# Splitting the first weight load of the third expert pair into two halves, with the matching load-semaphore counts

A Trainium2 kernel in raw Bass, reviewed for correctness before it was run.

## The reference

~~~python
import math
import jax, jax.numpy as jnp
from jax import lax
import numpy as np
D_MODEL = 1024
BATCH = 1
SEQ = 256
DEPTH = 1
DA_HEADS = 4
DA_HEAD_DIM = 64
DA_WIDTH = DA_HEADS * 2 * DA_HEAD_DIM
SB_HEADS = 8
SB_HEAD_DIM = 64
SB_WIDTH = SB_HEADS * SB_HEAD_DIM
ROPE_THETA = 10000.0
Q_BLOCK = 128
IN_SIZES = (DA_WIDTH, DA_WIDTH, DA_WIDTH, SB_WIDTH, SB_WIDTH, SB_WIDTH, D_MODEL, D_MODEL)
IN_WIDTH = 3 * DA_WIDTH + 3 * SB_WIDTH + 2 * D_MODEL
N_EXPERTS = 32
TOP_K = 4
D_FF = D_MODEL
SWIGLU_LIMIT = 7.0
SWIGLU_ALPHA = 1.702
MOE_BLOCK = 256
NORM_EPS = 1e-5
kernel_name = "hybrid_diffattn_stickbreak_moe"
def rms_norm(x, g):
    xf = x.astype(jnp.float32)
    y = xf * lax.rsqrt(jnp.mean(xf * xf, axis=-1, keepdims=True) + NORM_EPS)
    return (y * g.astype(jnp.float32)).astype(x.dtype)
def rope_tables(seq, dim):
    inv = 1.0 / (ROPE_THETA ** (jnp.arange(0, dim, 2, dtype=jnp.float32) / dim))
    ang = jnp.arange(seq, dtype=jnp.float32)[:, None] * inv[None, :]
    return jnp.cos(ang), jnp.sin(ang)
def apply_rope(x, cos, sin):
    xf = x.astype(jnp.float32)
    x1, x2 = jnp.split(xf, 2, axis=-1)
    c = cos[None, :, None, :]
    s = sin[None, :, None, :]
    return jnp.concatenate([x1 * c - x2 * s, x2 * c + x1 * s], axis=-1).astype(x.dtype)
def to_blocks(t):
    b, s = t.shape[:2]
    return jnp.moveaxis(t.reshape(b, s // Q_BLOCK, Q_BLOCK, *t.shape[2:]), 1, 0)
def from_blocks(t):
    t = jnp.moveaxis(t, 0, 1)
    return t.reshape(t.shape[0], t.shape[1] * t.shape[2], *t.shape[3:])
def diff_attention(q, k, v, lam, lambda_init, subln_g):
    b, s = q.shape[:2]
    nb = s // Q_BLOCK
    scale = DA_HEAD_DIM ** -0.5
    k_pos = jnp.arange(s)
    def block(args):
        qb, i = args
        q_pos = i * Q_BLOCK + jnp.arange(Q_BLOCK)
        sc = jnp.einsum('bqhd,bkhd->bhqk', qb, k, preferred_element_type=jnp.float32) * scale
        mask = k_pos[None, :] <= q_pos[:, None]
        p = jax.nn.softmax(jnp.where(mask, sc, -jnp.inf), axis=-1)
        p = p.reshape(b, DA_HEADS, 2, Q_BLOCK, s)
        w = p[:, :, 0] - lam * p[:, :, 1]
        return jnp.einsum('bhqk,bkhe->bqhe', w.astype(v.dtype), v)
    o = from_blocks(lax.map(block, (to_blocks(q), jnp.arange(nb))))
    o = rms_norm(o, subln_g) * (1.0 - lambda_init)
    return o.reshape(b, s, DA_WIDTH)
def stick_breaking_attention(q, k, v):
    b, s = q.shape[:2]
    nb = s // Q_BLOCK
    scale = SB_HEAD_DIM ** -0.5
    k_pos = jnp.arange(s)
    def block(args):
        qb, i = args
        q_pos = i * Q_BLOCK + jnp.arange(Q_BLOCK)
        z = jnp.einsum('bqhd,bkhd->bhqk', qb, k, preferred_element_type=jnp.float32) * scale
        mask = k_pos[None, :] < q_pos[:, None]
        log_1m = jnp.where(mask, jax.nn.log_sigmoid(-z), 0.0)
        suffix = lax.cumsum(log_1m, axis=3, reverse=True) - log_1m
        a = jnp.where(mask, jnp.exp(jax.nn.log_sigmoid(z) + suffix), 0.0)
        return jnp.einsum('bhqk,bkhd->bqhd', a.astype(v.dtype), v)
    o = from_blocks(lax.map(block, (to_blocks(q), jnp.arange(nb))))
    return o.reshape(b, s, SB_WIDTH)
def moe_ffn(h, w_router, b_router, w_gate, b_gate, w_up, b_up, w_down, b_down):
    n, d = h.shape
    logits = (h @ w_router + b_router).astype(jnp.float32)
    top_val, top_idx = lax.top_k(logits, TOP_K)
    gates = jax.nn.softmax(top_val, axis=-1).astype(h.dtype)
    m = n * TOP_K
    flat_e = top_idx.reshape(m)
    flat_tok = jnp.arange(m, dtype=jnp.int32) // TOP_K
    flat_g = gates.reshape(m)
    order = jnp.argsort(flat_e)
    sorted_e = flat_e[order]
    counts = jnp.bincount(flat_e, length=N_EXPERTS)
    padded = (counts + MOE_BLOCK - 1) // MOE_BLOCK * MOE_BLOCK
    starts = jnp.cumsum(counts) - counts
    pad_ends = jnp.cumsum(padded)
    pad_starts = pad_ends - padded
    dest = pad_starts[sorted_e] + jnp.arange(m, dtype=jnp.int32) - starts[sorted_e]
    n_blocks = (m + MOE_BLOCK - 1) // MOE_BLOCK + N_EXPERTS
    p_rows = n_blocks * MOE_BLOCK
    row_tok = jnp.zeros((p_rows,), jnp.int32).at[dest].set(flat_tok[order])
    row_gate = jnp.zeros((p_rows,), h.dtype).at[dest].set(flat_g[order])
    blk_e = jnp.minimum(
        jnp.searchsorted(pad_ends, jnp.arange(n_blocks, dtype=jnp.int32) * MOE_BLOCK, side='right'),
        N_EXPERTS - 1)
    xs = h[row_tok].reshape(n_blocks, MOE_BLOCK, d)
    def expert_block(args):
        xb, e = args
        g = xb @ w_gate[e] + b_gate[e]
        u = xb @ w_up[e] + b_up[e]
        g = jnp.minimum(g, SWIGLU_LIMIT)
        u = jnp.clip(u, -SWIGLU_LIMIT, SWIGLU_LIMIT)
        glu = g * jax.nn.sigmoid(SWIGLU_ALPHA * g)
        return ((u + 1.0) * glu) @ w_down[e] + b_down[e]
    out = lax.map(expert_block, (xs, blk_e)).reshape(p_rows, d)
    return jnp.zeros_like(h).at[row_tok].add(out * row_gate[:, None])
def setup_inputs(seed: int = 0) -> dict:
    key = jax.random.key(seed)
    ks = jax.random.split(key, 24)
    f32 = jnp.float32
    L, D, E, F = DEPTH, D_MODEL, N_EXPERTS, D_FF
    def nrm(k, shape, scale):
        return jax.random.normal(k, shape, f32) * scale
    return {
        "x": nrm(ks[0], (BATCH, SEQ, D), 1.0),
        "norm_mix_g": 1.0 + nrm(ks[1], (L, D), 0.01),
        "w_in": nrm(ks[2], (L, D, IN_WIDTH), D ** -0.5),
        "lambda_q1": nrm(ks[3], (L, DA_HEAD_DIM), 0.1),
        "lambda_k1": nrm(ks[4], (L, DA_HEAD_DIM), 0.1),
        "lambda_q2": nrm(ks[5], (L, DA_HEAD_DIM), 0.1),
        "lambda_k2": nrm(ks[6], (L, DA_HEAD_DIM), 0.1),
        "da_subln_g": 1.0 + nrm(ks[7], (L, 2 * DA_HEAD_DIM), 0.01),
        "w_da_out": nrm(ks[8], (L, DA_WIDTH, D), DA_WIDTH ** -0.5),
        "w_sb_out": nrm(ks[9], (L, SB_WIDTH, D), SB_WIDTH ** -0.5),
        "w_o": nrm(ks[10], (L, D, D), D ** -0.5),
        "norm_ffn_g": 1.0 + nrm(ks[11], (L, D), 0.01),
        "w_router": nrm(ks[12], (L, D, E), D ** -0.5),
        "b_router": nrm(ks[13], (L, E), 0.01),
        "w_gate": nrm(ks[14], (L, E, D, F), D ** -0.5),
        "b_gate": nrm(ks[15], (L, E, F), 0.01),
        "w_up": nrm(ks[16], (L, E, D, F), D ** -0.5),
        "b_up": nrm(ks[17], (L, E, F), 0.01),
        "w_down": nrm(ks[18], (L, E, F, D), F ** -0.5),
        "b_down": nrm(ks[19], (L, E, D), 0.01),
        "norm_final_g": 1.0 + nrm(ks[20], (D,), 0.01),
    }
def reference(x, norm_mix_g, w_in, lambda_q1, lambda_k1, lambda_q2, lambda_k2, da_subln_g,
              w_da_out, w_sb_out, w_o, norm_ffn_g, w_router, b_router, w_gate, b_gate,
              w_up, b_up, w_down, b_down, norm_final_g):
    b, s, d = x.shape
    cos, sin = rope_tables(s, DA_HEAD_DIM)
    split_points = np.cumsum(IN_SIZES)[:-1].tolist()
    for l in range(DEPTH):
        lambda_init = 0.8 - 0.6 * math.exp(-0.3 * l)
        h = rms_norm(x, norm_mix_g[l])
        proj = h @ w_in[l]
        qa, ka, va, qb, kb, vb, ga, gb = jnp.split(proj, split_points, axis=-1)
        qa = apply_rope(qa.reshape(b, s, 2 * DA_HEADS, DA_HEAD_DIM), cos, sin)
        ka = apply_rope(ka.reshape(b, s, 2 * DA_HEADS, DA_HEAD_DIM), cos, sin)
        va = va.reshape(b, s, DA_HEADS, 2 * DA_HEAD_DIM)
        lam = (jnp.exp(jnp.sum(lambda_q1[l].astype(jnp.float32) * lambda_k1[l].astype(jnp.float32)))
               - jnp.exp(jnp.sum(lambda_q2[l].astype(jnp.float32) * lambda_k2[l].astype(jnp.float32)))
               + lambda_init)
        ya = diff_attention(qa, ka, va, lam, lambda_init, da_subln_g[l]) @ w_da_out[l]
        yb = stick_breaking_attention(qb.reshape(b, s, SB_HEADS, SB_HEAD_DIM),
                                      kb.reshape(b, s, SB_HEADS, SB_HEAD_DIM),
                                      vb.reshape(b, s, SB_HEADS, SB_HEAD_DIM)) @ w_sb_out[l]
        mix = jax.nn.sigmoid(ga) * ya + jax.nn.sigmoid(gb) * yb
        x = x + mix @ w_o[l]
        h = rms_norm(x, norm_ffn_g[l]).reshape(b * s, d)
        y = moe_ffn(h, w_router[l], b_router[l], w_gate[l], b_gate[l], w_up[l], b_up[l],
                    w_down[l], b_down[l])
        x = x + y.reshape(b, s, d)
    return rms_norm(x, norm_final_g)
_drawn_inputs = setup_inputs
def setup_inputs(seed=0):
    import zlib
    import numpy as np
    out = dict(_drawn_inputs(seed))
    spreads = {}
    factors = {'lambda_q2': 25.781,
     'da_subln_g': 3.667,
     'b_gate': 21.592,
     'b_up': 31.649,
     'b_down': 51.857,
     'norm_final_g': 200.0,
     'norm_ffn_g': 3.603,
     'b_router': 2.703}
    for name, (base, spread) in spreads.items():
        noise = np.random.default_rng([zlib.crc32(name.encode()), seed]).standard_normal(out[name].shape)
        drawn = base * np.exp(spread * noise) if base else spread * noise
        out[name] = __import__('jax').numpy.asarray(drawn.astype(out[name].dtype))
    for name, factor in factors.items():
        out[name] = (out[name] * factor).astype(out[name].dtype)
    return out
~~~

## The kernel before

This version passed the check below.

Parts that the change does not touch are left out, as marked.

~~~python
from contextlib import ExitStack
import numpy as np
import concourse.bass as bass
import concourse.mybir as mybir
from concourse.alu_op_type import AluOpType as ALU
F32 = mybir.dt.float32
BF16 = mybir.dt.bfloat16
I32 = mybir.dt.int32
ACT = mybir.ActivationFunctionType
AX = mybir.AxisListType
P = 128
T = 256
NT = T // P
D = 1024
KC = D // P
HD = 64
HEADS = 8
DA_HEADS = 4
W512 = 512
E = 32
FF = 1024
TOP_K = 4
SLOTS = T // 4
ROUNDS = T // SLOTS
PAIRS = E // 2
PAIRS_PER_ITER = 2
ITERS = PAIRS // PAIRS_PER_ITER
SLOTS_AT_ALL = 12
SLOT_COLS = 4096
HEAD_RING = 8
HEAD_LOADS = 14
LOADS_PER_PAIR = 12
LOADS_PER_ITER = PAIRS_PER_ITER * LOADS_PER_PAIR
ROWS2 = 2 * D
FIRST_COLS = T + W512
NEXT = E + 2
BQ = FF // (P // E)
NORM_EPS = 1e-5
LAMBDA_INIT = 0.2
LIMIT = 7.0
ALPHA = 1.702
Q_SCALE = HD ** -0.5
MASKED = -1e30
TAKEN = 3e38
BLOCKS = 3 * P
C_ID, C_ROPE, C_IOTA, C_TRI, C_ONE, C_MDA, C_MSB, C_KEEP = 0, 128, 640, 704, 832, 960, 1216, 1344
C_SU, C_ONEP, C_E3 = 1344, 1472, 1600
C_END = C_E3 + NEXT
def constants():
# ... lines 50 to 58 left out
    for k, table in enumerate((np.cos(ang), np.sin(ang))):
        c[:, C_ROPE + k * T:C_ROPE + (k + 1) * T] = np.tile(table.T, (P // (HD // 2), 1))
# ... lines 61 to 74 left out
STEP_OF_SLOT = [QB, KB, VB, QA, KA, VA, GA0, GA1, GB0, GB1]
STEP_SLOT = {QB: 0, KB: 1, VB: 2, QA: 3, KA: 4, VA: 5, GA0: 6, GA1: 7, GB0: 8, GB1: 9}
STEP_COLS = {QA: 0, KA: 512, VA: 1024, QB: 1536, KB: 2048, VB: 2560, GA0: 3072, GA1: 3584, GB0: 4096, GB1: 4608}
DVE_STEPS_PER_ITER = 6
SC_PER_PAIR = 4
SC_AHEAD = SC_PER_PAIR - 1
SLOT_OF = [6, 7, 0, 8, 1, 9, 2, 3, 10, 4, 5, 11]
assert sorted(SLOT_OF) == list(range(SLOTS_AT_ALL))
UNITS = LOADS_PER_PAIR // 2
START_FILL = 8
HALVED = 5
def build(nc, x_d, first_d, lam_q1, lam_k1, lam_q2, lam_k2, subln_g, norm_ffn_g, w_router, b_router, b_gate, b_up,
          b_down4, norm_final_g, head_d, experts_d, const_d, out_d):
    ctx = ExitStack()
    with ctx:
        def sb(name, cols, dt=F32):
            return ctx.enter_context(nc.sbuf_tensor(name, [P, cols], dt))
        def sem(name):
            return ctx.enter_context(nc.semaphore(name))
        ring = sb("ring", SLOTS_AT_ALL * SLOT_COLS)
        def whole(s):
            at = SLOT_OF.index(s)
            return ring[:, at * SLOT_COLS:(at + 1) * SLOT_COLS]
        def unit(m):
            return ring[:, 2 * m * SLOT_COLS:2 * (m + 1) * SLOT_COLS]
        def slot(s, rows, cols):
            return whole(s).rearrange("p (c n) -> p c n", c=rows)
# ... lines 102 to 131 left out
        assert SLOT_OF.index(4) == SLOT_OF.index(10) + 1
        first = ring[:, SLOT_OF.index(10) * SLOT_COLS:SLOT_OF.index(10) * SLOT_COLS + KC + KC * FIRST_COLS]
        g_mix = first[:, 0:KC]
        first_c = first[:, KC:KC + KC * FIRST_COLS].rearrange("p (c n) -> p c n", c=KC)
# ... lines 136 to 210 left out
        ps = ctx.enter_context(nc.psum_tensor("ps", [P, 8 * W512], F32))
# ... lines 212 to 215 left out
        Y_B = 4
        slot_loaded = [sem(f"slot_loaded{s}") for s in range(SLOTS_AT_ALL)]
        unit_loaded = [sem(f"unit_loaded{m}") for m in range(UNITS)]
        ld_first, last_rows = [sem(f"ld_first{c}") for c in range(KC)], sem("last_rows")
        load_used = sem("load_used")
        early_rows, first_rows_used = sem("early_rows"), sem("first_rows_used")
        early_half = [sem(f"early_half{p}") for p in range(HALVED)]
# ... lines 223 to 263 left out
        def rounds_after_first(engine, body, before=None, resume=None):
            engine.wait_ge(nr_ready, 1)
            rounds = engine.value_load(nr_i[0:1, 0:1], min_val=1, max_val=ROUNDS)
            with engine.If(rounds > 1):
                if resume:
                    resume()
                with engine.Fori(1, rounds) as r:
                    if before:
                        before(r)
                    with engine.Fori(0, ITERS) as i:
                        body(i, r * ITERS + i)
            return rounds
        block = ctx.enter_context(nc.Block())
        @block.sync
        def _(sp_):
            def load_first():
                for c in range(KC):
                    lo = KC + c * FIRST_COLS if c else 0
                    hi = KC + (c + 1) * FIRST_COLS
                    sp_.dma_start(first[:, lo:hi], first_d[:, lo:hi]).then_inc(ld_first[c], 16)
            def small_loads():
                sp_.dma_start(cst2, const_d[:, C_TRI:C_KEEP]).then_inc(ld_const, 16)
                sp_.dma_start(rope_t, const_d[:, C_ROPE:C_ROPE + 2 * T]).then_inc(ld_const, 16)
                sp_.dma_start(iota, const_d[:, C_IOTA:C_IOTA + SLOTS]).then_inc(ld_const, 16)
                sp_.dma_start(r_w[:, 2304:2304 + C_END - C_KEEP], const_d[:, C_KEEP:C_END]).then_inc(ld_const2, 16)
                for w, b in enumerate((b_gate, b_up)):
                    sp_.dma_start(braw[:, w, :], b.rearrange("e (q n) -> (e q) n", n=BQ)).then_inc(ld_bias, 16)
                for k, v in enumerate((lam_q1, lam_k1, lam_q2, lam_k2)):
                    sp_.dma_start(lam_in[:, k * HD:(k + 1) * HD], v[0].partition_broadcast(P)).then_inc(ld_lam, 16)
                sp_.dma_start(g_ffn[:, :], norm_ffn_g).then_inc(ld_gffn, 16)
                sp_.dma_start(g_sub[:, :], subln_g[0].rearrange("(p c) -> p c", c=1)).then_inc(ld_gsub, 16)
            def later_loads():
                sp_.dma_start(br[:, :], b_router[0].partition_broadcast(P)).then_inc(ld_router, 16)
                sp_.dma_start(wr3, w_router.rearrange("(c p) e -> p c e", c=KC)).then_inc(ld_router, 16)
                sp_.wait_ge(bias_parts, 5)
                for k in range(3):
                    for q in range(P // E):
                        sp_.dma_start(bias3[k * E:(k + 1) * E, :, q * BQ:(q + 1) * BQ],
                                      bpart[k][q:P:P // E, :, :]).then_inc(ld_bias3, 16)
            load_first()
            for n in (1, 2, 3, 5, 6, 7, 8, 4, *range(9, HEAD_LOADS)):
                if n == 2:
                    small_loads()
                if n == 7:
                    for a in range(NT):
                        sp_.dma_start(x3[:, a, :], x_d[a * P:(a + 1) * P, :]).then_inc(ld_x[a], 16)
                if n == 4:
                    sp_.wait_ge(step_done, QB + 1)
                if n == HEAD_RING + 1:
                    later_loads()
                if n > HEAD_RING:
                    sp_.wait_ge(step_done, STEP_OF_SLOT[n - HEAD_RING] + 1)
                sp_.dma_start(whole(n % HEAD_RING), head_v[n - 1]).then_inc(slot_loaded[n % HEAD_RING], 16)
            def load_half(row, p):
                m, odd = divmod(p, 2)
                cols = slice(odd * SLOT_COLS, (odd + 1) * SLOT_COLS)
                sp_.dma_start(whole(SLOT_OF[p]), experts_v[row][:, cols]
                              ).then_inc(unit_loaded[m] if odd else slot_loaded[SLOT_OF[p]], 16)
            def load_columns(row, p, lo, hi, loaded):
                at = (p % 2) * SLOT_COLS
                sp_.dma_start(whole(SLOT_OF[p])[:, lo:hi], experts_v[row][:, at + lo:at + hi]).then_inc(loaded, 16)
            def load_unit(row, m):
                sp_.dma_start(unit(m), experts_v[bass.ds(row, 1)].rearrange("k p n -> (k p) n")
                              ).then_inc(unit_loaded[m], 16)
            def load_last(row):
                p = LOADS_PER_PAIR - 1
                for c, loaded in enumerate((last_rows, unit_loaded[UNITS - 1])):
                    cols = slice(c * (SLOT_COLS // 2), (c + 1) * (SLOT_COLS // 2))
                    from_cols = slice((2 + c) * (SLOT_COLS // 2), (3 + c) * (SLOT_COLS // 2))
                    sp_.dma_start(whole(SLOT_OF[p])[:, cols], experts_v[row][:, from_cols]).then_inc(loaded, 16)
            def load_iteration(i, it, closing=False):
                for q in range(PAIRS_PER_ITER):
                    if i is None and q == 0:
                        continue
                    n = it * PAIRS_PER_ITER + q
                    for m in range(UNITS):
                        row = ((0 if i is None else i) * PAIRS_PER_ITER + q) * UNITS + m
                        if not (closing or i is None):
                            sp_.wait_ge(load_used, n * LOADS_PER_PAIR + 2 * m + 2)
                            load_unit(row, m)
                            continue
                        for p in (2 * m, 2 * m + 1):
                            if i is None and p < HALVED:
                                sp_.wait_ge(first_rows_used, p + 1)
                                load_columns(row, p, 0, SLOT_COLS // 2, early_half[p])
                                sp_.wait_ge(load_used, n * LOADS_PER_PAIR + p + 1)
                                load_columns(row, p, SLOT_COLS // 2, SLOT_COLS,
                                             unit_loaded[m] if p % 2 else slot_loaded[SLOT_OF[p]])
                                continue
                            sp_.wait_ge(load_used, n * LOADS_PER_PAIR + p + 1)
                            if n == PAIRS - 1 and p == LOADS_PER_PAIR - 1:
                                load_last(row)
                            else:
                                load_half(row, p)
            slot_free = {6: (step_done, GA0 + 1), 7: (step_done, GA1 + 1), 8: (da_read, HEADS), 9: (tro, 1),
                         0: (step_done, GB0 + 1), 1: (step_done, GB1 + 1), 2: (yb_done, 4), 3: (ya_done, 4),
                         10: (mix_ready, 4), 4: (wo_done, 2), 5: (wo_done, 4), 11: (wo_done, 4)}
            for p in range(LOADS_PER_PAIR - 1):
                sp_.wait_ge(*slot_free[SLOT_OF[p]])
                load_half(p // 2, p)
                if SLOT_OF[p] == 10:
                    load_columns(UNITS - 1, LOADS_PER_PAIR - 1, SLOT_COLS // 2, SLOT_COLS, early_rows)
            sp_.wait_ge(*slot_free[SLOT_OF[LOADS_PER_PAIR - 1]])
            load_columns(UNITS - 1, LOADS_PER_PAIR - 1, 0, SLOT_COLS // 2, unit_loaded[UNITS - 1])
            sp_.wait_ge(rt_done, 2)
            sp_.dma_start(bd4, b_down4).then_inc(ld_bd4, 16)
            load_iteration(None, 0)
            with sp_.Fori(1, ITERS - 1) as i:
                load_iteration(i, i)
            load_iteration(ITERS - 1, ITERS - 1, closing=True)
            rounds = rounds_after_first(sp_, load_iteration)
            sp_.wait_ge(ht_done, rounds * (2 * PAIRS))
            sp_.dma_start(gfin, norm_final_g.partition_broadcast(P)).then_inc(ld_gfin, 16)
            for a in range(NT):
                for half in range(2):
                    cols = slice(half * W512, (half + 1) * W512)
                    sp_.wait_ge((fin_done0, fin_done)[a], half + 1)
                    sp_.dma_start(out_d[a * P:(a + 1) * P, cols], x3[:, a, cols]).then_inc(stored, 16)
            sp_.wait_ge(stored, 16 * 2 * NT)
        @block.gpsimd
        def _(pool):
            nc.gpsimd.memset(eps, NORM_EPS)
            nc.gpsimd.memset(ones, 1.0)
            nc.gpsimd.memset(ones_row, 1.0).then_inc(zeroed, 1)
            pool.wait_ge(h_ready, 2)
            pool.wait_ge(ld_const2, 16)
            stage = r_w[:, 2304:2304 + C_END - C_KEEP]
            nc.gpsimd.tensor_copy(su_b[:, :], stage[:, C_SU - C_KEEP:C_SU - C_KEEP + P])
            nc.gpsimd.tensor_copy(one_b[:, :], stage[:, C_ONEP - C_KEEP:C_ONEP - C_KEEP + P])
            nc.gpsimd.tensor_copy(e3_b[:, :], stage[:, C_E3 - C_KEEP:C_END - C_KEEP]).then_inc(const_cast, 1)
            own = Steps(pool, bias_parts)
            pool.wait_ge(ld_bias, 16 * 2)
            own.step(nc.gpsimd.tensor_copy(bpart[0], braw))
            for k in (1, 2):
                own.settle()
                own.step(nc.gpsimd.tensor_tensor(braw, braw, bpart[k - 1], ALU.subtract))
                own.settle()
                own.step(nc.gpsimd.tensor_copy(bpart[k], braw))
            assert own.n == 5
            pool.wait_ge(ld_gfin, 16)
            for half in range(2):
                cols = slice(half * W512, (half + 1) * W512)
                pool.wait_ge(y_added, half + 1)
                nc.gpsimd.tensor_tensor(xg[:, cols], x3[:, 0, cols], gfin[:, cols], ALU.mult).then_inc(fin_g, 1)
        @block.scalar
        def _(act):
            own = Steps(act, act_own)
            act.dma_start(ident, const_d[:, C_ID:C_ID + P]).then_inc(ld_id, 16)
            def root(a, b):
                return nc.scalar.activation(std[:, a:b], ssq[:, a:b], ACT.Sqrt, scale=1.0 / D, bias=eps)
            act.wait_ge(zeroed, 1)
            nc.scalar.activation(table_junk, ones_row, ACT.Sqrt)
            for b in range(2):
                for c in range(4 * b, 4 * b + 4):
                    act.wait_ge(ld_first[c], 16)
                nc.scalar.activation(squares[:, 4 * b:4 * b + 4, :], x_in[:, 4 * b:4 * b + 4, :],
                                     ACT.Square).then_inc(squared, 1)
            act.wait_ge(sum_spread, 1)
# ... lines 422 to 523 left out
            nc.scalar.copy(gates_T, bank(5)[:, 0:P]).then_inc(gates_T_ready, 1)
            def expert_iteration(i, it):
                for q in range(PAIRS_PER_ITER):
                    n = it * PAIRS_PER_ITER + q
                    first, second = pair_bank(q), pair_bank(q + 1)
                    act.wait_ge(g_clipped, n + 1)
# ... lines 530 to 536 left out
                    for b in range(2):
                        if b == 0:
                            act.wait_ge(down_done, n + 1)
                        else:
                            act.wait_ge(load_used, it * LOADS_PER_ITER + LOADS_PER_PAIR * (q + 2))
                        nc.scalar.copy(o_s[:, b * W512:(b + 1) * W512], bank(first + b)).then_inc(o_ready, 1)
            with act.Fori(0, ITERS) as i:
                expert_iteration(i, i)
            rounds_after_first(act, expert_iteration)
# ... lines 546 to 563 left out
        def _(dve):
# ... lines 565 to 847 left out
            for r in range(ROUNDS):
                own.step(nc.vector.tensor_scalar(nrd[:, r:r + 1], rt[:, 10:11], float(SLOTS * r) if r else -1.0, None,
                                                 ALU.is_gt))
            own.settle()
# ... lines 852 to 854 left out
            base = own.n
            def expert_iteration(i, it, closing=False):
                steps = Steps(dve, dve_own, it * DVE_STEPS_PER_ITER + base)
                for q in range(PAIRS_PER_ITER):
                    n = it * PAIRS_PER_ITER + q
                    pair = i * PAIRS_PER_ITER + q
                    first, second = pair_bank(q), pair_bank(q + 1)
                    dve.wait_ge(load_used, it * LOADS_PER_ITER + LOADS_PER_PAIR * (q + 1) + 4)
                    nc.vector.tensor_scalar(g_s, bank(first, 2), LIMIT, None, ALU.min).then_inc(g_clipped, 1)
                    for k in range(2):
# ... lines 865 to 874 left out
                    for half in range(2):
                        cols = slice(half * W512, (half + 1) * W512)
                        if half == 0:
                            dve.wait_ge(up_half, n + 1)
                        else:
                            dve.wait_ge(load_used, it * LOADS_PER_ITER + LOADS_PER_PAIR * (q + 1) + 8)
                        steps.step(nc.vector.tensor_scalar(u_s[:, cols], bank(second + half), LIMIT, -LIMIT, ALU.min,
                                                           ALU.max))
                        steps.settle()
                        nc.vector.scalar_tensor_tensor(out=g_s[:, cols], in0=u_s[:, cols], scalar=1.0, in1=g_s[:, cols],
                                                       op0=ALU.add, op1=ALU.mult).then_inc(act_ready, 1)
                    if not (closing and q == PAIRS_PER_ITER - 1):
                        gathered(n + 2, first)
                assert steps.n == DVE_STEPS_PER_ITER
            with dve.Fori(0, ITERS - 1) as i:
                expert_iteration(i, i)
            expert_iteration(ITERS - 1, ITERS - 1, closing=True)
            def next_round(r):
                nc.vector.tensor_scalar(rkx, rkx, -float(SLOTS), None, ALU.add).then_inc(rank_moved, 1)
# ... lines 894 to 912 left out
            for a in range(NT):
# ... lines 914 to 916 left out
                if a == 0:
                    continue
                for half in range(2):
                    cols = slice(half * W512, (half + 1) * W512)
# ... lines 921 to 923 left out
        def _(pe):
            mm = nc.tensor.matmul
            def wait_slot(n):
                pe.wait_ge(slot_loaded[n % HEAD_RING], 16 * (n // HEAD_RING + (1 if n % HEAD_RING else 0)))
            def project(i, halfway=None):
                n = STEP_SLOT[i]
# ... lines 930 to 934 left out
                if i in (VB, VA):
                    for a in range(NT):
                        for c in range(KC):
                            last = mm(bank(b + a), hT[:, c, a * P:(a + 1) * P], w[:, c, :], start=c == 0, stop=c == KC - 1)
                else:
                    for j in range(4):
                        if halfway and j == 2:
                            halfway()
                        for c in range(KC):
                            if i == KB and j == 0 and c % 4 == 0:
                                pe.wait_ge(h_ready, c // 4 + 1)
                            wj, h = w[:, c, j * P:(j + 1) * P], hT[:, c, :]
# ... lines 947 to 949 left out
            def spread_sum():
                pe.wait_ge(zeroed, 1)
                pe.wait_ge(summed, 1)
                mm(bank(0)[:, 0:T], ones, sums[0], start=True, stop=True).then_inc(sum_spread, 1)
            def project_first():
                for c in range(KC):
# ... lines 956 to 962 left out
            def stick_scores(g):
                for hh in (0, 2):
                    pair = [(2 * g + hh // 2, slice(j * HD, (j + 1) * HD), bank(4 + hh + j)) for j in range(2)]
                    for c, rows, z in pair:
                        mm(z[:, 0:T], kbT[rows, c, 0:P], qbT[rows, c, :], start=True, stop=True)
                    for c, rows, z in pair:
                        mm(z[:, T:BLOCKS], kbT[rows, c, P:T], qbT[rows, c, P:T], start=True, stop=True).then_inc(sb_z, 1)
            def stick_sums(g):
                pe.wait_ge(sb_sp, g + 1)
                for hh in range(4):
                    b = bank(4 + hh)
                    mm(b[:, 0:BLOCKS], tri_neg, sp[:, hh, :], start=True, stop=False)
                    mm(b[:, P:T], one_neg, sp[:, hh, T:BLOCKS], start=False, stop=True).then_inc(sb_r, 1)
            def stick_values(g):
                pe.wait_ge(sb_a, g + 1)
                for hh in (0, 2):
                    pair = [(j, 4 * g + j, bank(4)[j % 2 * HD:(j % 2 + 1) * HD, (j // 2) * T:(j // 2 + 1) * T])
                            for j in (hh, hh + 1)]
                    for j, h, o in pair:
                        mm(o, vb3[:, 0, h * HD:(h + 1) * HD], zb[:, j, 0:T], start=True, stop=False)
                    for j, h, o in pair:
                        last = mm(o[:, P:T], vb3[:, 1, h * HD:(h + 1) * HD], zb[:, j, T:BLOCKS], start=False,
                                  stop=True)
                last.then_inc(sb_o, 1)
            pe.wait_ge(zeroed, 1)
            for _ in range(START_FILL):
                mm(bank(1)[:, 0:P], ones, ones, start=True, stop=True)
            project_first()
            project(KB)
# ... lines 992 to 1006 left out
            def diff_scores(g):
                if g == 0:
                    pe.wait_ge(sb_ev, 2)
                else:
                    pe.wait_ge(da_read, 4)
                heads = [(slice(h * (HD // 2), (h + 1) * (HD // 2)), bank(4 + (4 * g + h + 1) % 4)) for h in range(4)]
                for keys, cols, queries in ((slice(0, P), slice(0, P), slice(0, P)),
                                            (slice(0, T), slice(P, BLOCKS), slice(P, T))):
                    for w in range(2):
                        for rows, s in heads:
                            last = mm(s[:, cols], qaT[rows, 2 * g + w, queries], kaT[rows, 2 * g + w, keys],
                                      start=w == 0, stop=w == 1)
                            if cols.start and w == 1:
                                last.then_inc(da_s, 1)
            project(GB0, halfway=lambda: diff_scores(0))
            pe.wait_ge(ld_id, 16)
            diff_scores(1)
            def transpose_weights(hd):
                pe.wait_ge(da_w, hd + 1)
                if hd >= 2:
                    pe.wait_ge(da_wt, hd - 1)
                else:
                    pe.wait_ge(da_read, HEADS)
                for k in range(3):
# ... lines 1031 to 1036 left out
            def head_values(hd):
# ... lines 1038 to 1040 left out
                v = va3[:, :, hd * P:(hd + 1) * P]
                mm(o[:, 0:P], w[:, 0:P], v[:, 0], start=True, stop=True)
                mm(o[:, P:T], w[:, P:T], v[:, 0], start=True, stop=False)
                mm(o[:, P:T], w[:, T:BLOCKS], v[:, 1], start=False, stop=True).then_inc(da_o, 1)
            project(GB1, halfway=first_weights)
            pe.wait_ge(evac[VA], 1)
# ... lines 1047 to 1063 left out
            def project_out(n, first_bank, heads, done):
                w = slot(n % HEAD_RING, 4, D)
                for j in range(KC):
# ... lines 1067 to 1069 left out
                    if j % 2:
                        last.then_inc(done, 1)
                    if n == 10 and j == 5:
                        transpose_outputs()
            project_out(10, 0, obT, yb_done)
# ... lines 1075 to 1123 left out
            for j in range(KC):
                last = second_tokens(j, 2, 1, T, W512)
                if j == 1:
                    pe.wait_ge(mask_ready, 1)
                    mm(bank(5)[:, 0:E], su_b[:, :], mask_b[:, 0, :], start=True, stop=True).then_inc(rk_first, 1)
                if j == 3:
                    router_transposes_quarter(0)
# ... lines 1131 to 1136 left out
            def fill(n):
                for _ in range(n):
                    mm(bank(6), su_b[0:3 * E, :], bias3[0:3 * E, 0, 0:W512], start=True, stop=True)
            pe.wait_ge(ld_bias3, 16 * 12)
            fill(2)
# ... lines 1142 to 1147 left out
            pe.wait_ge(mask_ready, 2)
            mm(r[:, E:2 * E], one_b[:, :], mask_b[:, 0, :], start=True, stop=False).then_inc(load_used, LOADS_PER_PAIR)
            mm(r[:, E:2 * E], su_b[:, :], mask_b[:, 1, :], start=False, stop=True)
            mm(r[:, 2 * E:3 * E], one_b[:, :], mask_b[:, 0, :], start=True, stop=False)
            mm(r[:, 2 * E:3 * E], one_b[:, :], mask_b[:, 1, :], start=False, stop=True).then_inc(rk_done, 1)
            def gather(banks, chunks):
                for c in chunks:
                    for a in range(NT):
                        last = mm(bank(banks + c // 4)[:, (c % 4) * P:(c % 4 + 1) * P], x3[:, a, c * P:(c + 1) * P],
                                  s_sel[:, a, :], start=a == 0, stop=a == NT - 1)
                    if c % 4 == 3:
                        last.then_inc(gat_done, 1)
                return last
            def biases(n, which, banks):
                for half in range(2):
                    mm(bank(banks + half), oh[n % 2][0:3 * E, :], bias3[0:3 * E, which, half * W512:(half + 1) * W512],
                       start=True, stop=False, skip_group_check=True)
            pe.wait_ge(oh_ready, 1)
            biases(0, 0, pair_bank(0))
            fill(2)
            def gather_part(b, lo, hi, done):
                for c in range(lo, hi):
                    for a in range(NT):
                        last = mm(bank(pair_bank(1) + b)[:, (c % 4) * P:(c % 4 + 1) * P], x3[:, a, c * P:(c + 1) * P],
                                  s_sel[:, a, :], start=a == 0, stop=a == NT - 1)
                last.then_inc(done, 1)
            pe.wait_ge(sel_ready, 1)
            gather_part(0, 0, 2, gat_first)
            gather_part(1, 2, 4, gat_done)
            def spread_gates():
                pe.wait_ge(g4_ready, 1)
                nc.tensor.transpose(bank(5)[:, 0:P], gs_r[:, 0:P], ident).then_inc(g4_done, 1)
            def start_y():
                pe.wait_ge(gates_T_ready, 1)
                pe.wait_ge(ld_bd4, 16)
                for r in range(4):
                    rows = slice(r * E, (r + 1) * E)
                    last = mm(bank(Y_B + r), gates_T[rows, :], bd4[rows, :], start=True, stop=True)
                last.then_inc(sc_done, SC_AHEAD)
            def expert_iteration(i, it, opening=False, closing=False):
                for q in range(PAIRS_PER_ITER):
                    n = it * PAIRS_PER_ITER + q
                    first_pair, last_pair = opening and q == 0, closing and q == PAIRS_PER_ITER - 1
                    first, second = pair_bank(q), pair_bank(q + 1)
                    def loaded(m):
                        s = SLOT_OF[m]
                        if opening and q == 1 and m < HALVED:
                            pe.wait_ge(early_half[m], 16)
                        if first_pair and m == LOADS_PER_PAIR - 1:
                            pe.wait_ge(early_rows, 16)
                        if m % 2 == 0 and (opening or closing):
                            before = len(range(s or HEAD_RING, HEAD_LOADS, HEAD_RING)) if s < HEAD_RING else 0
                            pe.wait_ge(slot_loaded[s], (before + (1 if opening else 3) + q) * 16)
                        elif last_pair and m == LOADS_PER_PAIR - 1:
                            pe.wait_ge(last_rows, 16)
                        else:
                            pe.wait_ge(unit_loaded[m // 2], (n + 1) * 16)
                        return whole(s).rearrange("p (c k n) -> p c k n", k=2, c=2)
                    def gate_or_up(which, banks):
                        if which == 1 or not first_pair:
                            biases(q, which, banks)
                        for m in range(4):
                            w = loaded(4 * which + m)
                            if which == 0 and m == 2 and first_pair:
                                pe.wait_ge(xT_first, 1)
                                gather_part(0, 4, 6, gat_mid)
                                gather_part(1, 6, KC, gat_done)
                                spread_gates()
                            if which == 0 and m == 3 and first_pair:
                                start_y()
                            if which == 0 and first_pair:
                                pe.wait_ge(*((xT_first, 1), (xT_ready, 1), (xT_mid, 1), (xT_ready, 2))[m])
                            elif which == 0 and m % 2 == 0:
                                pe.wait_ge(xT_ready, n * 2 + 1 + m // 2)
                            by_half = which == 1 and m == 3
                            for c, half in (((0, 0), (1, 0), (0, 1), (1, 1)) if by_half else
                                            ((0, 0), (0, 1), (1, 0), (1, 1))):
                                for k in range(2):
                                    rows = slice(k * SLOTS, (k + 1) * SLOTS)
                                    last = mm(bank(banks + half)[rows, :], xT[:, 2 * m + c, rows],
                                              w[:, c, k, half * W512:(half + 1) * W512], start=False,
                                              stop=m == 3 and c == 1, skip_group_check=True)
                                if by_half and (c, half) == (1, 0):
                                    last.then_inc(up_half, 1)
                                if first_pair and 4 * which + m < HALVED and (c, half) == (0, 1):
                                    last.then_inc(first_rows_used, 1)
                            last.then_inc(load_used, 1)
                            if which == 1 and m == 1:
                                transpose_gates()
                    def transpose_gates():
                        pe.wait_ge(gs_ready, n + 1)
                        for a in range(NT):
                            last = nc.tensor.transpose(bank(first)[:, a * P:(a + 1) * P], gs[:, a, :], ident)
                        last.then_inc(gt_done, 1)
                    pe.wait_ge(oh_ready, n + 1)
                    def gather_next():
                        pe.wait_ge(sel_ready, n + 2)
                        gather(first, range(KC))
                    gate_or_up(0, first)
                    gate_or_up(1, second)
                    pe.wait_ge(gt_ready, n + 1)
                    if q == 1 and not last_pair:
                        gather_next()
                    def transpose_hidden(b):
                        pe.wait_ge(act_ready, n * 2 + b + 1)
                        for c in range(4 * b, 4 * b + 4):
                            last = nc.tensor.transpose(bank(second + b)[:, (c % 4) * P:(c % 4 + 1) * P],
                                                       g_s[:, c * P:(c + 1) * P], ident)
                        last.then_inc(ht_done, 1)
                    transpose_hidden(0)
                    if q == 1 and not last_pair:
                        pe.wait_ge(xT_ready, n * 2 + 4)
                    def down(w, m, half, c):
                        for k in range(2):
                            rows = slice(k * SLOTS, (k + 1) * SLOTS)
                            last = mm(bank(first + half)[rows, :], hTm[:, 2 * m + c, rows],
                                      w[:, c, k, half * W512:(half + 1) * W512], start=m == 0 and c == 0,
                                      stop=m == 3 and c == 1, skip_group_check=True)
                        return last
                    def scatter(a, half):
                        if a == 0:
                            pe.wait_ge(o_ready, n * 2 + half + 1)
                        mm(bank(Y_B + 2 * a + half), g_T[:, a * P:(a + 1) * P], o_s[:, half * W512:(half + 1) * W512],
                           start=False, stop=True, skip_group_check=True).then_inc(sc_done, 1)
                    for m in range(3):
                        w = loaded(8 + m)
                        pe.wait_ge(hT_ready, n * 2 + m // 2 + 1)
                        for c in range(2):
                            for half in range(2):
                                last = down(w, m, half, c)
                        last.then_inc(load_used, 1)
                        if m == 0:
                            transpose_hidden(1)
                    w = loaded(11)
                    if last_pair:
                        down(w, 3, 0, 0)
                        down(w, 3, 1, 0)
                        pe.wait_ge(unit_loaded[UNITS - 1], (n + 1) * 16)
                        down(w, 3, 0, 1).then_inc(down_done, 1)
                        down(w, 3, 1, 1).then_inc(load_used, 1)
                    else:
                        for c in range(2):
                            last = down(w, 3, 0, c)
                        last.then_inc(down_done, 1)
                        for c in range(2):
                            last = down(w, 3, 1, c)
                        last.then_inc(load_used, 1)
                    for a in range(NT):
                        for half in range(2):
                            scatter(a, half)
                    if q == 0:
                        gather_next()
            expert_iteration(0, 0, opening=True)
            with pe.Fori(1, ITERS - 1) as i:
                expert_iteration(i, i)
            expert_iteration(ITERS - 1, ITERS - 1, closing=True)
            def gather_again():
                pe.wait_ge(sel_ready, PAIRS + 1)
# ... lines 1306 to 1309 left out
_PLAIN = ["lambda_q1", "lambda_k1", "lambda_q2", "lambda_k2", "da_subln_g"]
def by_partition(w, cols):
    return np.ascontiguousarray(w[:, cols].reshape(-1, P, cols.stop - cols.start).transpose(1, 0, 2)).reshape(P, -1)
def head_weights(a):
    out = np.empty((HEAD_LOADS, P, SLOT_COLS), np.float32)
    for n, step in enumerate(STEP_OF_SLOT):
        c0 = STEP_COLS[step]
# ... lines 1317 to 1322 left out
    for half in range(2):
        out[12 + half] = by_partition(a["w_o"], slice(half * W512, (half + 1) * W512))
    return out[1:].reshape((HEAD_LOADS - 1) * P, SLOT_COLS)
def first_operands(a):
    x_cols = by_partition(a["x"].reshape(T, D).T, slice(0, T)).reshape(P, KC, T)
# ... lines 1328 to 1330 left out
def expert_weights(a):
    out = np.empty((PAIRS, 3, 2, P, 4, 2, D), np.float32)
    for w, name in enumerate(("w_gate", "w_up", "w_down")):
        out[:, w] = a[name].reshape(PAIRS, 2, 2, 4, P, D).transpose(0, 2, 4, 3, 1, 5)
    return out.reshape(PAIRS * UNITS * P, 2 * SLOT_COLS)
def kernel(**inputs):
    import concourse.bacc as bacc
    from concourse.bass_utils import run_bass_kernel_spmd
    nc = bacc.Bacc("TRN2", target_bir_lowering=False, num_devices=1, dynamic_dma_scratch_size=1024)
    a = {name: np.asarray(v) for name, v in inputs.items()}
    a = {name: v if name == "norm_final_g" else v[0] for name, v in a.items()}
    arrays, args = {}, []
    def give(name, array):
        array = np.ascontiguousarray(array)
        arrays[f"in_{name}"] = array
        args.append(nc.dram_tensor(f"in_{name}", array.shape, mybir.dt.from_np(array.dtype), kind="ExternalInput").ap())
# ... lines 1347 to 1361 left out
    args.append(nc.dram_tensor("out", (T, D), F32, kind="ExternalOutput").ap())
# ... lines 1363 to 1366 left out
~~~

## The change

The third expert pair's first 4 MiB unit is loaded as two column halves. The first half can then start as soon as the tensor engine has finished with load 0 of the pair before, without waiting for load 1. To do this, iteration 1 is peeled out of the sync engine's loop and marked `opening`. Both halves count on `unit_loaded[0]`, so the tensor engine's later waits on that semaphore each expect one extra completion of 16.

~~~diff
--- before.py
+++ after.py
@@ -330,18 +330,23 @@
                 for c, loaded in enumerate((last_rows, unit_loaded[UNITS - 1])):
                     cols = slice(c * (SLOT_COLS // 2), (c + 1) * (SLOT_COLS // 2))
                     from_cols = slice((2 + c) * (SLOT_COLS // 2), (3 + c) * (SLOT_COLS // 2))
                     sp_.dma_start(whole(SLOT_OF[p])[:, cols], experts_v[row][:, from_cols]).then_inc(loaded, 16)
-            def load_iteration(i, it, closing=False):
+            def load_iteration(i, it, opening=False, closing=False):
                 for q in range(PAIRS_PER_ITER):
                     if i is None and q == 0:
                         continue
                     n = it * PAIRS_PER_ITER + q
                     for m in range(UNITS):
                         row = ((0 if i is None else i) * PAIRS_PER_ITER + q) * UNITS + m
-                        if not (closing or i is None):
+                        if not (closing or i is None or (opening and n == PAIRS_PER_ITER and m == 0)):
                             sp_.wait_ge(load_used, n * LOADS_PER_PAIR + 2 * m + 2)
                             load_unit(row, m)
+                            continue
+                        if n == PAIRS_PER_ITER and m == 0:
+                            for p in range(2):
+                                sp_.wait_ge(load_used, n * LOADS_PER_PAIR + p + 1)
+                                load_columns(row, p, 0, SLOT_COLS, unit_loaded[0])
                             continue
                         for p in (2 * m, 2 * m + 1):
                             if i is None and p < HALVED:
                                 sp_.wait_ge(first_rows_used, p + 1)
@@ -367,9 +372,10 @@
             load_columns(UNITS - 1, LOADS_PER_PAIR - 1, 0, SLOT_COLS // 2, unit_loaded[UNITS - 1])
             sp_.wait_ge(rt_done, 2)
             sp_.dma_start(bd4, b_down4).then_inc(ld_bd4, 16)
             load_iteration(None, 0)
-            with sp_.Fori(1, ITERS - 1) as i:
+            load_iteration(1, 1, opening=True)
+            with sp_.Fori(2, ITERS - 1) as i:
                 load_iteration(i, i)
             load_iteration(ITERS - 1, ITERS - 1, closing=True)
             rounds = rounds_after_first(sp_, load_iteration)
             sp_.wait_ge(ht_done, rounds * (2 * PAIRS))
@@ -1200,9 +1206,10 @@
                             pe.wait_ge(slot_loaded[s], (before + (1 if opening else 3) + q) * 16)
                         elif last_pair and m == LOADS_PER_PAIR - 1:
                             pe.wait_ge(last_rows, 16)
                         else:
-                            pe.wait_ge(unit_loaded[m // 2], (n + 1) * 16)
+                            parts = 1 if m // 2 == 0 and not opening else 0
+                            pe.wait_ge(unit_loaded[m // 2], (n + 1 + parts) * 16)
                         return whole(s).rearrange("p (c k n) -> p c k n", k=2, c=2)
                     def gate_or_up(which, banks):
                         if which == 1 or not first_pair:
                             biases(q, which, banks)
~~~

## The check

The check is the build for the chip, then a run in the instruction-level simulator with its race detector on. The run must end, and the outputs must be finite and agree with the reference within bounds. The ways it can end:

A. it passes
B. a data race: two accesses to the same memory (SBUF, PSUM or DRAM) that nothing orders, a PSUM bank conflict among them
C. a semaphore race: a wait that different increments can meet, or an increment or clear that is not ordered with a wait and can change what the wait sees
D. deadlock or hang: instructions wait on each other for ever, whether the build finds the cycle, the simulator stops, or the run times out
E. NaN or inf turns up in an output or on the way
F. wrong values: finite, but they differ from the reference by more than the check allows
G. a read of memory that was never written or still holds another tile's data, or an access out of bounds
H. the build refuses the kernel: no space, an operand or instruction that the hardware rules do not allow, or a check of the builder such as low-precision accumulation
I. the chip stops the program with an error

## The review, before the run

Constants: ITERS = 8, UNITS = 6, LOADS_PER_PAIR = 12. `load_used` starts from 12, so pair n's load p finishes at 12(n+1)+p+1.

**Totals on `unit_loaded[0]`.** Pair 0 (odd load p=1) brings it to 16 and pair 1 (p=1) to 32. Pair 2 now adds two DMAs, giving 64. Pair 3 gives 80 and pair 13 gives 240. The closing pairs add one odd half each, giving 256 and 272. The tensor engine waits for `(n + 1 + parts) * 16`: 64 at n=2, 80 at n=3, 256 at n=14 and 272 at n=15. For n=0 and 1, `opening` gives parts=0, so it waits for 16 and 32. Later rounds add one `load_unit` per pair and keep the same offset. All totals agree, so no wait starves.

**Loop split.** The sync engine now runs iteration 0, iteration 1, `Fori(2, ITERS - 1)` and the closing iteration, so each pair is loaded once. In `Fori` bodies `opening` is False, so `n == PAIRS_PER_ITER` is never evaluated on a register expression. On closing, n is 14 or 15; with `i is None`, n is 1. Neither takes the new branch.

**Addresses.** `load_columns(row, p, 0, SLOT_COLS, ...)` with row 12 and p = 0, 1 writes positions 0 and 1 from columns 0:4096 and 4096:8192. Together these are the bytes that `load_unit` moved. `load_unit` now also gets an integer row through `bass.ds(row, 1)`, which carries a small build risk.

**Overwriting the ring.** Half p waits for `load_used` >= 24+p+1, meaning pair 1 has finished reading load p. Neither write overtakes its reader.

**Which increment meets which wait.** This is the least trusted place.
- In pair 1, the tensor engine finishes m=0 and `last.then_inc(load_used, 1)` brings `load_used` to 25. It then enters `loaded(1)`, waits for `early_half[1]`, and waits for `unit_loaded[0]` >= 32. That wait stands for the second half of pair 1's load 1.
- At 25 the sync engine may issue pair 2's p=0 half, which also increments `unit_loaded[0]` by 16.
- Nothing orders this increment after the wait for 32. The old code waited for 26 before any pair 2 increment on this semaphore, and reaching 26 proves that the wait for 32 has passed.
- Nothing orders it after pair 1's p=1 DMA either. The sync engine issued that DMA earlier but never waited for it.
- The semaphore stands at 16 from pair 0. The wait for 32 can therefore be met by pair 1's p=1, by pair 2's p=0, or by a mix of their per-engine increments. In the latter cases the matmuls of m=1 would read columns 2048:4096 of `whole(SLOT_OF[1])` before they have landed.

The Trainium skill's "DMA: Bandwidth & Descriptors" page says that DMAs on one queue do not complete in order, and that two in-flight DMAs sharing a semaphore can satisfy a wait meant for the earlier one. `early_half[1]` covers only the first 2048 columns, so it does not close the gap.

Elsewhere the code avoids this pattern. `load_half` puts even loads on `slot_loaded` and only odd loads on `unit_loaded`; `early_half`, `early_rows` and `last_rows` are separate too. The new branch puts the even half on the odd half's semaphore.

In simulated time pair 1's load was queued eleven load steps earlier and will probably land first, so the values would be right. A race detector should still object to the unordered increment. The wait for 64 in pair 2 needs both halves and is sound. Pair 3's load waits for 38, after pair 2's wait on m=1, and is also sound.

PSUM use, matmul flags, numerics and the output path are untouched.

Chances: A 10%, B 8%, C 77%, D 1%, E 0.5%, F 1%, G 0.5%, H 2%, I 0%.

Forecast: C

## The result

The version failed with a semaphore race.

~~~text
SemaphoreRace: SP (I-170) increments semaphore 112:unit_loaded0 from 32 to 48 and is not ordered after PE (I-2633)'s wait for it >= 32, which can be met by SP (I-142) (incremented it to 32) and also by this update: on hardware the wait may pass after either.
~~~

## The repair

A later version passed the same check. Against the failing version:

~~~diff
--- before.py
+++ after.py
@@ -210,18 +210,19 @@
         ones_row = sb("ones_row", 2)[:, :]
         ps = ctx.enter_context(nc.psum_tensor("ps", [P, 8 * W512], F32))
         def bank(b, n=1):
             return ps[:, b * W512:(b + n) * W512]
         def pair_bank(q):
             return 2 * (q % 2)
         Y_B = 4
         slot_loaded = [sem(f"slot_loaded{s}") for s in range(SLOTS_AT_ALL)]
         unit_loaded = [sem(f"unit_loaded{m}") for m in range(UNITS)]
+        third_even = sem("third_even")
         ld_first, last_rows = [sem(f"ld_first{c}") for c in range(KC)], sem("last_rows")
         load_used = sem("load_used")
         early_rows, first_rows_used = sem("early_rows"), sem("first_rows_used")
         early_half = [sem(f"early_half{p}") for p in range(HALVED)]
         ld_x = [sem(f"ld_x{a}") for a in range(NT)]
         ld_id, ld_const, ld_const2 = sem("ld_id"), sem("ld_const"), sem("ld_const2")
         ld_lam, ld_gsub, ld_router = sem("ld_lam"), sem("ld_gsub"), sem("ld_router")
         ld_bd4, ld_gfin, ld_bias, ld_bias3 = sem("ld_bd4"), sem("ld_gfin"), sem("ld_bias"), sem("ld_bias3")
         ld_gffn = sem("ld_gffn")
@@ -337,21 +338,21 @@
                         continue
                     n = it * PAIRS_PER_ITER + q
                     for m in range(UNITS):
                         row = ((0 if i is None else i) * PAIRS_PER_ITER + q) * UNITS + m
                         if not (closing or i is None or (opening and n == PAIRS_PER_ITER and m == 0)):
                             sp_.wait_ge(load_used, n * LOADS_PER_PAIR + 2 * m + 2)
                             load_unit(row, m)
                             continue
                         if n == PAIRS_PER_ITER and m == 0:
-                            for p in range(2):
+                            for p, loaded in enumerate((third_even, unit_loaded[0])):
                                 sp_.wait_ge(load_used, n * LOADS_PER_PAIR + p + 1)
-                                load_columns(row, p, 0, SLOT_COLS, unit_loaded[0])
+                                load_columns(row, p, 0, SLOT_COLS, loaded)
                             continue
                         for p in (2 * m, 2 * m + 1):
                             if i is None and p < HALVED:
                                 sp_.wait_ge(first_rows_used, p + 1)
                                 load_columns(row, p, 0, SLOT_COLS // 2, early_half[p])
                                 sp_.wait_ge(load_used, n * LOADS_PER_PAIR + p + 1)
                                 load_columns(row, p, SLOT_COLS // 2, SLOT_COLS,
                                              unit_loaded[m] if p % 2 else slot_loaded[SLOT_OF[p]])
                                 continue
@@ -1201,20 +1202,21 @@
                             pe.wait_ge(early_half[m], 16)
                         if first_pair and m == LOADS_PER_PAIR - 1:
                             pe.wait_ge(early_rows, 16)
                         if m % 2 == 0 and (opening or closing):
                             before = len(range(s or HEAD_RING, HEAD_LOADS, HEAD_RING)) if s < HEAD_RING else 0
                             pe.wait_ge(slot_loaded[s], (before + (1 if opening else 3) + q) * 16)
                         elif last_pair and m == LOADS_PER_PAIR - 1:
                             pe.wait_ge(last_rows, 16)
                         else:
-                            parts = 1 if m // 2 == 0 and not opening else 0
-                            pe.wait_ge(unit_loaded[m // 2], (n + 1 + parts) * 16)
+                            if m == 0:
+                                pe.wait_ge(third_even, 16)
+                            pe.wait_ge(unit_loaded[m // 2], (n + 1) * 16)
                         return whole(s).rearrange("p (c k n) -> p c k n", k=2, c=2)
                     def gate_or_up(which, banks):
                         if which == 1 or not first_pair:
                             biases(q, which, banks)
                         for m in range(4):
                             w = loaded(4 * which + m)
                             if which == 0 and m == 2 and first_pair:
                                 pe.wait_ge(xT_first, 1)
                                 gather_part(0, 4, 6, gat_mid)
~~~

## Which parts matter

Each of these was run through the same check:

- only the part of the repair at lines 219 to 219 (from `ld_first, last_rows = [sem(f"ld_first{c}") for c in range(KC)], sem("l`) of the failing version: failed with a semaphore race, as before
- the repair without its part at lines 346 to 348 (from `for p in range(2):`) of the failing version: failed with a semaphore race, as before
- the repair without its part at lines 1210 to 1211 (from `parts = 1 if m // 2 == 0 and not opening else 0`) of the failing version: deadlocked ("DeadlockException: Deadlock detected! / simulate(): machine quiescent with 8 timeline(s) still parked — deadlock: /   core 0 I-1238: parked on SemWait { wait: SyncWait { sync_type: semaphore, id: 128, ant_name: Some("load_used"), wait_mode: sem_ge_reg, wait_value: None, wait_reg: Some("DVE_tmp_1235") }, receive_overhead_ns: 7 }")

## Why

The fault is in the new SP branch: `sp_.wait_ge(load_used, n * LOADS_PER_PAIR + p + 1)` followed by `load_columns(row, p, 0, SLOT_COLS, unit_loaded[0])`. For p = 0 the guard is one PE step too early for the semaphore it increments.

The numbers are these. `load_used` starts at 12, pair 0 takes it to 24, and pair 1's load 0 takes it to 25. The guard for pair 2's first half is 2·12 + 0 + 1 = 25. Once PE makes that increment, SP may issue the DMA.

PE's next step in pair 1 is `loaded(1)`. It waits for `early_half[1]` and then for `unit_loaded[0]` >= (1 + 1 + 0)·16 = 32. In code order this wait stands after the increment that releases SP, so nothing puts SP's new increment behind the wait.

`unit_loaded[0]` is 16 after pair 0 and 32 after pair 1's load 1. Pair 2's first half takes it from 32 to 48. That is the message: the DMA that took the semaphore to 32 and the one that takes it to 48 can both meet the wait for 32. By these values, I-142 is pair 1's second half of load 1, I-170 is pair 2's even half, and I-2633 is the wait in `loaded(1)` of pair 1.

The old code did not have this problem. Its single `load_unit` waited for 24 + 2 = 26, and PE reaches 26 only after passing the wait for 32.

The cure is in the SP lines of the repair. `for p, loaded in enumerate((third_even, unit_loaded[0]))` moves the even half to its own semaphore. The odd half stays on `unit_loaded[0]` behind a guard of 26, so the first increment past 32 again follows the wait. This restores the order and does more than quiet the checker.

The part runs agree:
- The declaration of `third_even` alone leaves the same race.
- Without the SP lines, the run still fails with a semaphore race, as before. The missing producer of `third_even` would also stop PE at pair 2, but the race is reported first.
- With the SP lines but the old PE lines, the run deadlocks instead, so the race is gone and the count is now wrong.

The deadlock follows from the counts. `unit_loaded[0]` gains only 16 for pair 2, reaching 48, while `parts` still asks for (2 + 1 + 1)·16 = 64. PE stands in `loaded(0)` of pair 2, before the matmuls of loads 0 and 1, with `load_used` at 36. SP has issued pair 2's loads and stands before pair 3's `load_unit`, which needs 38. Each waits for an increment that the other makes after its own wait. The tool prints one parked wait, on `load_used`, with a register named for DVE. DVE's waits on `load_used` would stall in the same way. With `load_used` at 36, that fits DVE's second trip (`it` = 1), whose first wait on it needs 24 + 12 + 4 = 40; the waits of the first trip need at most 32.

The PE lines of the repair therefore belong with the SP lines. `pe.wait_ge(third_even, 16)` covers the even half, and the plain `(n + 1) * 16` matches one increment per pair. `third_even` rises only once, so the later waits for it pass at once.

The peeled iteration, the addresses and the `parts` totals were consistent and did not cause the race. Delaying the p = 0 guard to 26 while keeping one semaphore should also order the increment, but it would give up the early start (not run).

## On a chip

It could do harm on a chip: the wait for 32 could be met partly by pair 2's even half, and PE would then read columns 2048:4096 of pair 1's load 1 before all of them had landed. This rests on the Trainium skill's "DMA: Bandwidth & Descriptors" page, which reports stale reads on trn2 when two DMAs in flight share a semaphore. Here the two DMAs are separated by pair 1's loads 2 to 11 on the same queue, so one DMA engine would have to lag another by a long way; no chip run is shown.

## The review in hindsight

The forecast was right, and so was the cause. The deciding step was to put PE's increment to 25 before its wait and compare it with the new guard: "Nothing orders this increment after the wait for 32. The old code waited for 26 before any pair 2 increment on this semaphore, and reaching 26 proves that the wait for 32 has passed."

The review did not stop at matching totals, which all agreed. It asked which increments could meet each wait. It also saw that `early_half[1]` covers only half of the columns. It expected pair 1's load to land first in simulated time, and the message shows that order: to 32, then from 32 to 48. The evidence shows no real flaw in the review.

## What to carry to other kernels

When a load is split so that one part starts earlier, compare the new guard with the consumer's waits on the semaphore the part increments; a guard that frees the buffer may come before a wait that is still pending. Matching totals show that enough increments exist for each wait, but they do not show that those increments can all happen, nor that each wait is met by its own increment. Give the early part its own semaphore, as the Trainium skill's "DMA: Bandwidth & Descriptors" page advises for each slot in flight. Add the consumer's wait for that semaphore and change its other counts in the same step: the run with only the producer's side changed deadlocked.
